# Two-layer transformer trunk with attention, retention, dense and expert feed-forward layers

A Trainium2 kernel in raw Bass, and a series of changes to it. Each change is traced through the code, then its result is given.

The kernel runs 256 tokens through two layers that mix attention and retention; layer 0 is followed by a dense feed-forward stage and layer 1 by routed experts, in one or two passes over eight experts. DMA streams the weights into the 11-slot ring `raw`. ScalarE copies each 1024-column piece into a high part in `w_hi` (6 slots), and VectorE, or GpSimd for every fourth piece, writes the remainder to `w_lo` (3 slots), so that TensorE can sum three kinds of product per piece in PSUM. The counters `hi_made`, `lo_vec`, `lo_pool` and `piece_used` order makers and users of these slots. In the expert loop TensorE gathers the chosen tokens through `pick` into banks 2 and 3, and spreads each expert's output back through `put`.

## The inputs

The reference program's inputs, by name, type and shape:

~~~text
x: float32 [1, 256, 1024]
ln_mix: float32 [2, 1024]
w_in: float32 [2, 1024, 2304]
w_out: float32 [2, 1024, 1024]
rel_bias_table: float32 [32, 8]
sinks: float32 [2, 8]
ln_ffn: float32 [2, 1024]
ffn_w_gate: float32 [1, 1024, 2816]
ffn_w_up: float32 [1, 1024, 2816]
ffn_w_down: float32 [1, 2816, 1024]
router_w: float32 [1, 1024, 8]
exp_w_gate: float32 [1, 8, 1024, 2816]
exp_w_up: float32 [1, 8, 1024, 2816]
exp_w_down: float32 [1, 8, 2816, 1024]
ln_final: float32 [1024]
~~~

## The kernel

This version passes the check below. Parts that the changes do not touch are left out, as marked.

~~~python
from contextlib import ExitStack
import numpy as np
import concourse.bass as bass
from concourse import mybir
F32 = mybir.dt.float32
F32R = mybir.dt.float32r
I32 = mybir.dt.int32
ALU = mybir.AluOpType
ACT = mybir.ActivationFunctionType
AX = mybir.AxisListType.X
P = 128
SEQ, D_MODEL, DEPTH = 256, 1024, 2
TT = SEQ // P
DK = D_MODEL // P
CHUNK, HEAD_DIM = 64, 64
NCH = SEQ // CHUNK
ATT_HEADS, KV_HEADS = 8, 2
PAIRS = ATT_HEADS // 2
RET_HEADS, RET_V = 4, 128
D_ATT = ATT_HEADS * HEAD_DIM
D_IN = 2304
COL_K, COL_V = 512, 640
COL_RQ, COL_RV, COL_RG = 768, 1280, 1792
N_BUCKETS, MAX_DISTANCE = 32, 128
D_FF = 2816
N_EXPERTS = 8
EPS = 1e-6
NEG = -1e30
REL = 192
UNIT = 2048
PIECE = UNIT // 2
RING = 11
HIGHS, LOWS = 6, 3
IN_N = 256
IN_UNITS = D_IN // IN_N
OUT_UNITS = DK // 2
FC = 256
NJ = D_FF // FC
FT = D_FF // P
GU_UNITS = 2 * NJ
DOWN_UNITS = FT // 2
FFN_UNITS = GU_UNITS + DOWN_UNITS
FFN_PIECES = 2 * FFN_UNITS
GU_PIECES = 2 * GU_UNITS
MIX_UNITS = IN_UNITS + OUT_UNITS
MIX_PIECES = 2 * MIX_UNITS
FRONT_UNITS = 2 * MIX_UNITS + FFN_UNITS
FRONT_PIECES = 2 * FRONT_UNITS
IN_PIECES = 2 * IN_UNITS
PROB_TURN, RET_TURN, ATT_OUT, RET_OUT, YR_TURN = 12, 13, 14, 17, 20
RET_SCORE = {15: (0, 1), 16: (2, 3)}
SPREAD_BANKS = (4, 5, 2, 3)
C_ID, C_IOTA, C_TRI, C_ONE, C_DEC = 0, 128, 256, 384, 512
C_COS = C_DEC + RET_HEADS * 256
C_SIN = C_COS + TT * 64
C_RANK = C_SIN + TT * 64
C_FOLD = C_RANK + TT * N_EXPERTS
C_ALL = C_FOLD + N_EXPERTS
CHOSEN = 1000.0
def by_pool(p):
    return p % 4 == 3
def lows(p, first=0):
    if p < first:
        done = [-sum(by_pool(q) == b for q in range(p + 1, first)) for b in (False, True)]
    else:
        done = [sum(by_pool(q) == b for q in range(first, p + 1)) for b in (False, True)]
    return done
def constants():
# ... lines 69 to 74 left out
    c[0:2 * N_EXPERTS, C_FOLD:C_FOLD + N_EXPERTS] = np.tile(np.eye(N_EXPERTS), (2, 1))
# ... lines 76 to 82 left out
    sign = np.tile([-1.0, 1.0], 32)
# ... lines 84 to 89 left out
def bucket_rows():
    rel = np.arange(REL) - 127
    half = N_BUCKETS // 2
    exact = half // 2
    dist = np.abs(rel)
    ratio = np.log(np.maximum(dist, 1).astype(np.float32) / np.float32(exact)).astype(np.float32)
    large = exact + (ratio / np.float32(np.log(MAX_DISTANCE / exact)) * np.float32(half - exact)).astype(np.int32)
    bucket = np.where(rel > 0, half, 0) + np.where(dist < exact, dist, np.minimum(large, half - 1))
    return (np.arange(N_BUCKETS)[:, None] == bucket[None, :]).astype(np.float32)
class Chain:
    def __init__(self, eng, sem):
        self.eng, self.sem, self.n = eng, sem, 0
    def __call__(self, ins):
        self.n += 1
        ins.then_inc(self.sem, 1)
        self.eng.wait_ge(self.sem, self.n)
    def also(self, ins):
        self.n += 1
        ins.then_inc(self.sem, 1)
def trunk(nc, x, ln_mix, w_in, w_out, rel_bias_table, sinks, ln_ffn, ffn_w_gate, ffn_w_up, ffn_w_down,
          router_w, exp_w_gate, exp_w_up, exp_w_down, ln_final, consts, buckets, out):
    with ExitStack() as ctx:
        def sb(name, shape, dt=F32):
            return ctx.enter_context(nc.sbuf_tensor(name, shape, dt))
        def sem(name):
            return ctx.enter_context(nc.semaphore(name))
# ... lines 116 to 138 left out
        posx = sb("posx", [P, TT, 17])
        gatex = sb("gatex", [P, TT, 17])
        rstd_e = sb("rstd_e", [P, 1])
        table_first = sb("table_first", [P, 1])
        passes_i = sb("passes_i", [P, 1], I32)
        rw_sb = sb("rw_sb", [P, DK, N_EXPERTS])
        rw_parts = sb("rw_parts", [P, DK, 2 * N_EXPERTS], F32R)
        arena = sb("arena", [P, 48640 // 4])
        base_of = nc.sbuf_base - 48640
        def at(name, offset, shape, dt=F32):
            return nc.alloc_sbuf_tensor_at(name, shape, dt, offset=base_of + offset)
# ... lines 150 to 186 left out
        psum = ctx.enter_context(nc.psum_tensor("psum", [P, 8, 512], F32))
        def bank(b):
            return psum[:, b, :]
        def turned(n, k):
            b = ((0, 1, 4, 5) if n == 2 else (0, 1, 2, 3))[k // 2]
            return psum[:, b, (k % 2) * SEQ:(k % 2 + 1) * SEQ]
        def gain_of(n, k):
            col = ((n % 2) * DEPTH + n // 2) * DK + k
            return gain_col[:, col:col + 1]
        def proj_bank(layer, u, t):
            return 4 + (2 * u + t + 2 * layer) % 4
        def xg_lo(t, k):
            return (aT_hi, aT_lo)[t][:, k, P:2 * P]
        ident = cst[:, C_ID:C_ID + P]
# ... lines 201 to 203 left out
        skew = nc.dram_tensor("skew", [ATT_HEADS, 64, REL], F32, kind="Internal").ap()
# ... lines 205 to 251 left out
        def landed_by(kind):
            return 32 if kind == "gu" else 16
# ... lines 254 to 264 left out
        def wait_lows(eng, p, lead=(0, 0), first=0):
            b = by_pool(p)
            eng.wait_ge((lo_vec, lo_pool)[b], lead[b] + lows(p, first)[b])
        assert FRONT_PIECES % 4 == FFN_PIECES % 4 and FFN_UNITS % RING == 0
        assert FFN_PIECES % HIGHS == 0 and FFN_PIECES % LOWS == 0
        def high_slot(p):
            return w_hi[:, (p - FRONT_PIECES) % HIGHS, :]
        def low_slot(p):
            return w_lo[:, (p - FRONT_PIECES) % LOWS, :]
        def raw_piece(slot, half):
            return raw[:, slot, half * PIECE:(half + 1) * PIECE]
        def high_part(act, p):
            if p >= FRONT_PIECES:
                return
            if p % 2 == 0:
                act.wait_ge(raw_landed[(p // 2) % RING], front_landed[p // 2])
            if p >= HIGHS:
                act.wait_ge(piece_used, p - HIGHS + 1)
            nc.scalar.activation(high_slot(p), raw_piece((p // 2) % RING, p % 2), ACT.Copy).then_inc(hi_made, 1)
        def low_part(eng, p, pool):
            if p >= FRONT_PIECES or by_pool(p) != pool:
                return
            eng.wait_ge(hi_made, p + 1)
            if p >= LOWS:
                eng.wait_ge(piece_used, p - LOWS + 1)
            eng.tensor_tensor(low_slot(p), raw_piece((p // 2) % RING, p % 2),
                              high_slot(p).bitcast(F32), ALU.subtract).then_inc((lo_vec, lo_pool)[pool], 1)
        def high_part_e(act, i, q):
            if q >= FFN_PIECES:
                return
            slot = e_slot[q // 2]
            if q % 2 == 0:
                act.wait_ge(raw_landed[slot], e_total[slot] * i + (front_total[slot] + e_landed[q // 2]))
            act.wait_ge(piece_used, FFN_PIECES * i + (FRONT_PIECES + q - HIGHS + 1))
            nc.scalar.activation(w_hi[:, q % HIGHS, :], raw_piece(slot, q % 2), ACT.Copy).then_inc(hi_made, 1)
        def low_part_e(eng, i, q, pool):
            if q >= FFN_PIECES or by_pool(q) != pool:
                return
            eng.wait_ge(hi_made, FFN_PIECES * i + (FRONT_PIECES + q + 1))
            eng.wait_ge(piece_used, FFN_PIECES * i + (FRONT_PIECES + q - LOWS + 1))
            eng.tensor_tensor(w_lo[:, q % LOWS, :], raw_piece(e_slot[q // 2], q % 2),
                              w_hi[:, q % HIGHS, :].bitcast(F32), ALU.subtract).then_inc((lo_vec, lo_pool)[pool], 1)
        block = ctx.enter_context(nc.Block())
        @block.sync
        def _(sp):
            def load(kind, slot, u, gate, up, down):
                if kind == "gu":
                    j, half = u // 2, u % 2
                    dst = raw[:, slot, :].rearrange("p (k g n) -> p k g n", k=4, g=2)
                    for g, w in enumerate((gate, up)):
                        src = w[half * 4 * P:(half + 1) * 4 * P, j * FC:(j + 1) * FC]
                        sp.dma_start(dst[:, :, g, :], src.rearrange("(k p) n -> p k n", p=P)).then_inc(raw_landed[slot], 16)
                else:
                    dst = raw[:, slot, :].rearrange("p (k n) -> p k n", k=2)
                    src = down[u * 2 * P:(u + 1) * 2 * P, :]
                    sp.dma_start(dst, src.rearrange("(k p) n -> p k n", p=P)).then_inc(raw_landed[slot], 16)
            def load_x(h):
                cols = slice(512 * h, 512 * (h + 1))
                sp.dma_start(x_sb[:, :, cols], x[0, :, cols].rearrange("(t p) d -> p t d", p=P)).then_inc(x_landed[h], 16)
# ... lines 324 to 350 left out
            def load_expert(i, e):
                for m in range(FFN_UNITS):
# ... lines 353 to 364 left out
                    if m < GU_UNITS:
                        j, hf = m // 2, m % 2
                        dst = raw[:, slot, :].rearrange("p (k g n) -> p k g n", k=4, g=2)
                        for g, w in enumerate((exp_w_gate, exp_w_up)):
                            src = w[0, bass.ds(e, 1), hf * 4 * P:(hf + 1) * 4 * P, j * FC:(j + 1) * FC]
                            sp.dma_start(dst[:, :, g, :], src.rearrange("e (k p) n -> p (e k) n", p=P)).then_inc(raw_landed[slot], 16)
                    else:
                        u = m - GU_UNITS
                        dst = raw[:, slot, :].rearrange("p (k n) -> p k n", k=2)
                        src = exp_w_down[0, bass.ds(e, 1), u * 2 * P:(u + 1) * 2 * P, :]
                        sp.dma_start(dst, src.rearrange("e (k p) n -> p (e k) n", p=P)).then_inc(raw_landed[slot], 16)
            with sp.Fori(0, N_EXPERTS) as i:
                load_expert(i, i)
# ... lines 378 to 389 left out
        def _(pool):
            pool.dma_start(sink_all[:], sinks.rearrange("l h -> (l h)").partition_broadcast(P)).then_inc(sinks_landed, 16)
            pool.dma_start(rw_sb[:], router_w[0].rearrange("(k p) e -> p k e", p=P)).then_inc(rw_landed, 16)
            def rope(layer, part):
                u = 3 + part
                pool.wait_ge(proj_act, IN_UNITS * layer + u + 1)
# ... lines 396 to 399 left out
                for t in range(TT):
# ... lines 401 to 404 left out
                    sin = cst[:, C_SIN + 64 * t:C_SIN + 64 * (t + 1)].unsqueeze(1).to_broadcast([P, 4, 64])
                    pool.tensor_tensor(dst, src, cos, ALU.mult).then_inc(pool_links, 1)
                    pool.tensor_tensor(tmp[:, :, 0::2], src[:, :, 1::2], sin[:, :, 0::2], ALU.mult).then_inc(pool_links, 1)
                    pool.tensor_tensor(tmp[:, :, 1::2], src[:, :, 0::2], sin[:, :, 1::2], ALU.mult).then_inc(pool_links, 1)
                    done = TT * (2 * layer + part) + t + 1
                    pool.wait_ge(pool_links, 3 * done)
                    pool.tensor_tensor(dst, dst, tmp, ALU.add).then_inc(roped, 1)
                    pool.wait_ge(roped, done)
            low = lambda p: low_part(pool, p, True)
# ... lines 414 to 416 left out
            for layer in range(DEPTH):
                for s in range(MIX_PIECES):
# ... lines 419 to 426 left out
                    if layer == 1 and s == RET_OUT:
                        pool.wait_ge(att_done, 2)
                        pool.dma_start(gain[:], ln_ffn[1].partition_broadcast(P)).then_inc(gain_landed, 16)
                    low(first + s + LOWS)
                first += MIX_PIECES
                if layer == 0:
                    for s in range(FFN_PIECES):
                        low(first + s + LOWS)
                    first += FFN_PIECES
            pool.wait_ge(gain_landed, 16)
            pool.wait_ge(x_added, 12)
            for t in range(TT):
                pool.tensor_tensor(xg[:, t, :], x_sb[:, t, :], gain[:], ALU.mult).then_inc(xg_made, 1)
            pool.wait_ge(router_done, 1)
            for t in range(TT):
                pool.wait_ge(xg_hi_made, t + 1)
                pool.tensor_tensor((aT_hi, aT_lo)[t][:, :, P:2 * P], xg[:, t, :].rearrange("p (k d) -> p k d", d=P),
                                   xg_hi[:, t, :].bitcast(F32).rearrange("p (k d) -> p k d", d=P), ALU.subtract).then_inc(xg_lo_made, 1)
            pool.wait_ge(xg_made, TT)
            pool.dma_start(gain[:], ln_final.partition_broadcast(P)).then_inc(gain_landed, 16)
            pool.wait_ge(route_ready, 1)
            n = pool.value_load(passes_i[0:1, 0:1], min_val=1, max_val=2)
            with pool.Fori(0, n * N_EXPERTS) as i:
# ... lines 450 to 452 left out
        def _(act):
# ... lines 454 to 457 left out
            def norm_squares(n):
                if n == 0:
                    for h in range(2):
                        act.wait_ge(x_landed[h], 16)
                elif n < 4:
                    act.wait_ge(x_added, 4 * n)
                for t in range(TT):
                    nc.scalar.activation(squares[:, t, :], x_sb[:, t, :], ACT.Square,
                                         accum_out=ssum[:, t:t + 1]).then_inc(squared, 1)
            def norm_root(n):
                act.wait_ge(var_made, n + 1)
                nc.scalar.activation(rstd[:, 1, :], rstd[:, 0, :], ACT.Sqrt).then_inc(root_made, 1)
            def turned_high(n, tiles=range(DK)):
                for k in tiles:
                    if k % 2 == 0:
                        act.wait_ge(h_turned, 4 * n + k // 2 + 1)
                    nc.scalar.activation(aT_hi[:, k, :], turned(n, k), ACT.Copy, scale=gain_of(n, k)).then_inc(h_hi, 1)
# ... lines 475 to 478 left out
            for layer in range(DEPTH):
                n = 2 * layer
                turned_high(n, range(4))
                high(0 if layer == 0 else first - 1 + HIGHS)
                turned_high(n, range(4, DK))
                if layer == 0:
                    high(1)
# ... lines 486 to 493 left out
                for s in range(MIX_PIECES):
                    if s < IN_PIECES and s % 2 == 1:
                        u = s // 2
                        act.wait_ge(rstd_made, n + 1)
                        act.wait_ge(piece_used, first + 2 * u + 2)
                        if u == COL_K // IN_N:
                            keys = psum[:, proj_bank(layer, u, 0), 0:128].rearrange("p (h d) -> p h d", h=KV_HEADS)
                            for twice in range(2):
                                nc.scalar.activation(k_twice[:, 0, :, twice, :], keys, ACT.Copy,
                                                     scale=rstd[:, 2, 0:1]).then_inc(k_doubled, 1)
                        nc.scalar.activation(proj[:, 0, u * IN_N:(u + 1) * IN_N], psum[:, proj_bank(layer, u, 0), 0:IN_N],
                                             ACT.Copy, scale=rstd[:, 2, 0:1]).then_inc(proj_act, 1)
                    if s == 6:
                        act.wait_ge(qk_turned, layer + 1)
                        nc.scalar.activation(q_att[:, :, 0:P], bank(0).rearrange("p (k t) -> p k t", k=4), ACT.Copy).then_inc(qk_ready, 1)
                        nc.scalar.activation(k_att[:], bank(2).rearrange("p (k t) -> p k t", k=2), ACT.Copy).then_inc(qk_ready, 1)
                    if s == 8:
                        act.wait_ge(max_ready, layer + 1)
                        for c in range(NCH):
                            for p in range(PAIRS):
                                col = c * PAIRS + p
                                nc.scalar.activation(score[:, c, p, :], score[:, c, p, :], ACT.Exp, bias=nmax[:, col:col + 1],
                                                     accum_out=psums[:, col:col + 1]).then_inc(exp_done, 1)
                        nc.scalar.activation(esink[:], esink[:], ACT.Exp).then_inc(exp_done, 1)
                    if s == PROB_TURN:
                        for c in (0, 1):
                            act.wait_ge(prob_turned, NCH * layer + c + 1)
                            nc.scalar.activation(probT[:, c, :], bank(c), ACT.Copy).then_inc(probT_act, 1)
                    if s == RET_TURN:
# ... lines 523 to 530 left out
                    if layer == 0 and s == 21:
                        act.wait_ge(rw_landed, 16)
                        nc.scalar.activation(rw_parts[:, :, 0:N_EXPERTS], rw_sb[:], ACT.Copy).then_inc(rw_split, 1)
                    if s == 9:
                        high(first + 8 + HIGHS)
                    if s not in (8, MIX_PIECES - 1):
                        high(first + s + HIGHS)
                    if s == 17:
                        act.wait_ge(proj_act, IN_UNITS * (layer + 1))
                        act.wait_ge(proj_vec, IN_UNITS * (layer + 1))
                        for t in range(TT):
                            g = proj[:, t, COL_RG:COL_RG + 512]
                            nc.scalar.activation(g, g, ACT.Silu).then_inc(swished, 1)
                        act.wait_ge(r_out, TT * (layer + 1))
                        for t in range(TT):
                            nc.scalar.activation(o_sq[:, t, :], bank(2 + t), ACT.Square).then_inc(r_squared, 1)
                    if s == 18:
                        act.wait_ge(rvar_made, layer + 1)
                        nc.scalar.activation(rroot[:], rvar[:], ACT.Sqrt).then_inc(rroot_made, 1)
                    if s == YR_TURN:
                        act.wait_ge(yr_turned, layer + 1)
                        for t in range(TT):
                            nc.scalar.activation(aT_hi[:, 4:8, t * P:(t + 1) * P], bank(t).rearrange("p (k t) -> p k t", k=4),
                                                 ACT.Copy).then_inc(yr_hi, 1)
                first += MIX_PIECES
                n = 2 * layer + 1
                turned_high(n, range(4))
                high(first - 1 + HIGHS)
                turned_high(n, range(4, DK))
                if layer == 1:
                    break
                norm_squares(n)
                norm_root(n)
                def dense_high(j):
                    act.wait_ge(hid_turned, j + 1)
                    nc.scalar.activation(hdT_hi[:, 2 * j:2 * j + 2, :], bank(4 + j % 2).rearrange("p (k t) -> p k t", k=2),
                                         ACT.Copy).then_inc(hidT_hi, 1)
                for s in range(FFN_PIECES):
                    j = s // 4
                    if s < GU_PIECES and s % 4 == 3:
                        act.wait_ge(rstd_made, n + 1)
                        for t in range(TT):
                            act.wait_ge(piece_used, first + 4 * j + 4)
                            if j >= 1:
                                act.wait_ge(hid_turned, j)
                            nc.scalar.activation(hid_d[:, t, :], psum[:, (2 * j + t) % 4, 0:FC], ACT.Silu,
                                                 scale=rstd[:, 2, t:t + 1]).then_inc(gate_made, 1)
                    if s % 4 == 1 and 1 <= j <= NJ:
                        dense_high(j - 1)
                    if s < FFN_PIECES - 1:
                        high(first + s + HIGHS)
                first += FFN_PIECES
            norm_squares(3)
            norm_root(3)
            for t in range(TT):
                act.wait_ge(xg_made, t + 1)
                nc.scalar.activation(xg_hi[:, t, :], xg[:, t, :], ACT.Copy).then_inc(xg_hi_made, 1)
            act.wait_ge(gap_made, 1)
            nc.scalar.activation(rc[4][:], rc[3][:], ACT.Exp).then_inc(e2_made, 1)
            act.wait_ge(route_ready, 1)
            n_pass = act.value_load(passes_i[0:1, 0:1], min_val=1, max_val=2)
            def gather_high(i):
                act.wait_ge(gathered, i + 1)
                for b in range(2):
                    ins = nc.scalar.activation(aT_hi[:, 4 * b:4 * b + 4, 0:P], bank(2 + b).rearrange("p (k t) -> p k t", k=4), ACT.Copy)
                    ins.then_inc(g_hi, 1)
            def output_high(i):
                act.wait_ge(piece_used, FFN_PIECES * i + FRONT_PIECES)
                for b in range(2):
                    nc.scalar.activation(oe_hi[:, 512 * b:512 * (b + 1)], bank(6 + b), ACT.Copy).then_inc(oe_hi_made, 1)
            with act.Fori(0, n_pass * N_EXPERTS) as i:
                nc.scalar.activation(table_first[:], ssum[:, 0:1], ACT.Silu)
                for q in range(HIGHS):
                    if q == 2:
                        gather_high(i)
                    if q == HIGHS - 1:
                        act.wait_ge(banks_cleared, 1)
                        output_high(i)
                    high_part_e(act, i, q)
                for q in range(FFN_PIECES):
                    j = q // 4
                    if q < GU_PIECES and q % 4 == 3:
                        act.wait_ge(piece_used, FFN_PIECES * i + (FRONT_PIECES + 4 * j + 4))
                        if j == 0:
                            act.wait_ge(rstd_e_made, i + 1)
                        if j >= 2:
                            act.wait_ge(e_turned, NJ * i + (j - 1))
                        nc.scalar.activation(hid_e[:, j % 2, :], psum[:, j % 2, 0:FC], ACT.Silu, scale=rstd_e[:]).then_inc(e_gate, 1)
                    if q % 4 == 1 and 1 <= j <= NJ:
                        act.wait_ge(e_turned, NJ * i + j)
                        nc.scalar.activation(heT_hi[:, 2 * (j - 1):2 * j, :], psum[:, 4 + (j - 1) % 2, 0:256].rearrange("p (k t) -> p k t", k=2),
                                             ACT.Copy).then_inc(e_hi, 1)
                    if q == 9:
                        act.wait_ge(pick_turned, i + 1)
                        nc.scalar.activation(put[:], psum[:, 2, 0:TT * P], ACT.Copy).then_inc(put_ready, 1)
                    high_part_e(act, i, q + HIGHS)
            output_high(n_pass * N_EXPERTS)
            nc.scalar.activation(table_first[:], rstd[:, 0, 0:1], ACT.Sqrt)
            for t in range(TT):
                act.wait_ge(x_added, n_pass * (4 * N_EXPERTS) + (16 + 2 * (t - 1)))
                nc.scalar.activation(squares[:, t, :], x_sb[:, t, :], ACT.Square, accum_out=ssum[:, t:t + 1]).then_inc(squared, 1)
            for t in range(TT):
                act.wait_ge(var_made, 5 + t)
                nc.scalar.activation(rstd[:, 1, t:t + 1], rstd[:, 0, t:t + 1], ACT.Sqrt).then_inc(root_made, 1)
        @block.vector
        def _(dve):
            link = Chain(dve, vec_links)
            low = lambda p: low_part(dve, p, False)
            def factor(var, root, scratch, fac):
                link(dve.reciprocal(fac, root))
                link(dve.tensor_tensor(scratch, fac, fac, ALU.mult))
                link(dve.tensor_tensor(scratch, scratch, var, ALU.mult))
                link(dve.tensor_scalar(scratch, scratch, -0.5, 1.5, ALU.mult, ALU.add))
                return dve.tensor_tensor(fac, fac, scratch, ALU.mult)
            def norm_var(n):
                dve.wait_ge(squared, TT * (n + 1))
                dve.tensor_scalar(rstd[:, 0, :], ssum[:], 1.0 / D_MODEL, EPS, ALU.mult, ALU.add).then_inc(var_made, 1)
            def norm_factor(n):
                dve.wait_ge(root_made, n + 1)
                factor(rstd[:, 0, :], rstd[:, 1, :], newton[:, 0, 0:2], rstd[:, 2, :]).then_inc(rstd_made, 1)
                dve.wait_ge(rstd_made, n + 1)
            def turned_low(n, tiles=range(DK)):
                for k in tiles:
                    dve.wait_ge(h_hi, DK * n + (k | 1) + 1)
                    dve.scalar_tensor_tensor(out=aT_lo[:, k, :], in0=turned(n, k), scalar=gain_of(n, k), in1=aT_hi[:, k, :].bitcast(F32),
                                             op0=ALU.mult, op1=ALU.subtract).then_inc(h_lo, 1)
            def add_to_x(n, banks, last):
                for half in range(2):
                    for t in range(TT):
                        if 2 * half + t < 3:
                            dve.wait_ge(product_out, 3 * n + 2 * half + t + 1)
                        else:
                            dve.wait_ge(piece_used, last + 1)
                        xs = x_sb[:, t, 512 * half:512 * (half + 1)]
                        dve.tensor_tensor(xs, bank(banks[2 * t + half]), xs, ALU.add).then_inc(x_added, 1)
            dve.wait_ge(t_landed, 32)
            dve.tensor_copy(table_rows[:], table_sb[:].unsqueeze(2).to_broadcast([N_BUCKETS, ATT_HEADS, 64])).then_inc(rows_ready, 1)
            dve.wait_ge(gain_ready, 1)
            first = 0
            for layer in range(DEPTH):
                n = 2 * layer
                turned_low(n, range(4))
                low(0 if layer == 0 else first - 1 + LOWS)
                turned_low(n, range(4, DK))
                if layer == 0:
                    low(1)
# ... lines 677 to 684 left out
                for s in range(MIX_PIECES):
                    if s < IN_PIECES and s % 2 == 1:
                        u = s // 2
                        dve.wait_ge(rstd_made, n + 1)
                        dve.wait_ge(piece_used, first + 2 * u + 2)
                        if u == COL_K // IN_N:
                            keys = psum[:, proj_bank(layer, u, 1), 0:128].rearrange("p (h d) -> p h d", h=KV_HEADS)
                            for twice in range(2):
                                dve.tensor_scalar(k_twice[:, 1, :, twice, :], keys, rstd[:, 2, 1:2], None, ALU.mult).then_inc(k_doubled, 1)
                        dve.tensor_scalar(proj[:, 1, u * IN_N:(u + 1) * IN_N], psum[:, proj_bank(layer, u, 1), 0:IN_N],
                                          rstd[:, 2, 1:2], None, ALU.mult).then_inc(proj_vec, 1)
                    if layer == 0 and s == 21:
                        dve.wait_ge(rw_split, 1)
# ... lines 698 to 706 left out
                    if s == 7:
                        dve.wait_ge(bias_landed, 32)
                        dve.wait_ge(pad_ready, layer + 1)
                        for c in range(NCH):
                            lo = 64 if c == 0 else 0
                            dve.wait_ge(scored, NCH * layer + c + 1)
                            link(dve.scalar_tensor_tensor(
                                out=score[:, c, :, lo:128], in0=bank(c).rearrange("p (k s) -> p k s", k=PAIRS)[:, :, lo:128],
# ... lines 715 to 730 left out
                    if s == PROB_TURN:
                        for c in (2, 3):
                            dve.wait_ge(prob_turned, NCH * layer + c + 1)
                            dve.tensor_copy(probT[:, c, :], bank(c)).then_inc(probT_vec, 1)
                    if s == RET_TURN:
# ... lines 736 to 746 left out
                            ya = slice(t * P, (t + 1) * P)
                            dve.tensor_tensor(aT_lo[:, 0:4, ya], bank(t).rearrange("p (k t) -> p k t", k=4),
                                              aT_hi[:, 0:4, ya].bitcast(F32), ALU.subtract).then_inc(ya_lo, 1)
                    if s < MIX_PIECES - 1:
                        low(first + s + LOWS)
                    if s == 17:
                        for t in range(TT):
                            dve.wait_ge(r_squared, TT * layer + t + 1)
                            link(dve.tensor_reduce(rsum[:, 4 * t:4 * t + 4], o_sq[:, t, :].rearrange("p (h e) -> p h e", e=RET_V), AX, ALU.add))
                        dve.tensor_scalar(rvar[:], rsum[:], 1.0 / RET_V, EPS, ALU.mult, ALU.add).then_inc(rvar_made, 1)
                        dve.wait_ge(swished, TT * (layer + 1))
                        for t in range(TT):
# ... lines 759 to 772 left out
                                              aT_hi[:, 4:8, yr].bitcast(F32), ALU.subtract).then_inc(yr_lo, 1)
                first += MIX_PIECES
                add_to_x(2 * layer, (4, 5, 6, 7), first - 1)
                turned_low(2 * layer + 1, range(4))
                low(first - 1 + LOWS)
                turned_low(2 * layer + 1, range(4, DK))
                if layer == 1:
                    break
                n = 1
                norm_var(n)
                norm_factor(n)
                for s in range(FFN_PIECES):
# ... lines 785 to 792 left out
                        cols = slice(2 * (j - 1), 2 * j)
                        dve.tensor_tensor(hdT_lo[:, cols, :], bank(4 + (j - 1) % 2).rearrange("p (k t) -> p k t", k=2),
                                          hdT_hi[:, cols, :].bitcast(F32), ALU.subtract).then_inc(hidT_lo, 1)
                    if s < FFN_PIECES - 1:
                        low(first + s + LOWS)
                first += FFN_PIECES
                add_to_x(1, (6, 7, 2, 3), first - 1)
            link.also(dve.memset(mask3[:, 2 * N_EXPERTS:], 0.0))
            link.also(dve.memset(posx[:, :, 16:17], -1.0))
            link(dve.memset(gatex[:, :, 0:1], 0.0))
            dve.wait_ge(router_done, 1)
# ... lines 804 to 811 left out
            def wide(c):
                return c.unsqueeze(2).to_broadcast([P, TT, N_EXPERTS])
            def first_largest(values, top, hot):
                link(dve.tensor_reduce(top, values, AX, ALU.max))
                link(dve.tensor_tensor(tmp, values, wide(top), ALU.is_equal))
                link(dve.tensor_tensor(tmp, tmp, order, ALU.mult))
                link(dve.tensor_reduce(col, tmp, AX, ALU.max))
                link(dve.tensor_tensor(hot, tmp, wide(col), ALU.is_equal))
            first_largest(lg, top1, hot1)
            link(dve.scalar_tensor_tensor(out=rest, in0=hot1, scalar=-3e38, in1=lg, op0=ALU.mult, op1=ALU.add))
            first_largest(rest, top2, hot2)
            dve.tensor_tensor(mask, hot1, hot2, ALU.add).then_inc(mask_made, 1)
            link.also(dve.tensor_tensor(diff, top2, top1, ALU.subtract))
            norm_factor(3)
            dve.tensor_tensor(gap, diff, rstd[:, 2, :], ALU.mult).then_inc(gap_made, 1)
            dve.wait_ge(mask_made, 1)
            dve.wait_ge(ranked, 1)
# ... lines 829 to 831 left out
            def mark_slots(i):
                for t in range(TT):
                    slot = posx[:, t, i:i + 1] if isinstance(i, int) else posx[:, t, bass.ds(i, 1)]
                    dve.tensor_scalar(pick[:, t, :], iota, slot, None, ALU.is_equal).then_inc(picked, 1)
            def gather_low(i):
                for b in range(2):
                    dve.wait_ge(g_hi, 2 * i + (b + 1))
                    dve.tensor_tensor(aT_lo[:, 4 * b:4 * b + 4, 0:P], bank(2 + b).rearrange("p (k t) -> p k t", k=4),
                                      aT_hi[:, 4 * b:4 * b + 4, 0:P].bitcast(F32), ALU.subtract).then_inc(g_lo, 1)
            def rstd_low(i):
                dve.wait_ge(gathered, i + 1)
                dve.tensor_copy(rstd_e[:], psum[:, 5, 300:301]).then_inc(rstd_e_made, 1)
            def output_low(i):
                for b in range(2):
                    dve.wait_ge(oe_hi_made, 2 * i + (b + 1))
                    cols = slice(512 * b, 512 * (b + 1))
                    dve.tensor_tensor(oe_lo[:, cols], bank(6 + b), oe_hi[:, cols].bitcast(F32), ALU.subtract).then_inc(oe_lo_made, 1)
            def add_output(i):
                dve.wait_ge(x_added, 4 * i + 12)
                for t in range(TT):
                    for half in range(2):
                        dve.wait_ge(spread, 4 * i + (2 * t + half + 1))
                        xs = x_sb[:, t, 512 * half:512 * (half + 1)]
                        dve.scalar_tensor_tensor(out=xs, in0=bank(SPREAD_BANKS[2 * t + half]), scalar=gatex[:, t, bass.ds(i, 1)], in1=xs,
                                                 op0=ALU.mult, op1=ALU.add).then_inc(x_added, 1)
            mark_slots(0)
            link.also(dve.tensor_scalar(posx[:, :, 8:16], posx[:, :, 0:8], -float(P), None, ALU.add))
# ... lines 859 to 865 left out
            link(dve.tensor_tensor(tmp, hot2, wide(part2), ALU.mult))
            for r in range(2):
                link.also(dve.tensor_tensor(gatex[:, :, 8 * r + 1:8 * r + 9], gates, tmp, ALU.add))
            for b in range(2):
                dve.memset(oe_hi[:, 512 * b:512 * (b + 1)].bitcast(F32), 0.0).then_inc(put_cleared, 1)
            dve.memset(put[:].bitcast(F32), 0.0).then_inc(put_cleared, 1)
            dve.wait_ge(route_ready, 1)
            n_pass = dve.value_load(passes_i[0:1, 0:1], min_val=1, max_val=2)
            with dve.Fori(0, n_pass * N_EXPERTS) as i:
                rstd_low(i)
                gather_low(i)
                for q in range(LOWS):
                    low_part_e(dve, i, q, False)
                output_low(i)
                for q in range(FFN_PIECES):
                    j = q // 4
                    if q == 2:
                        add_output(i)
                    if q < GU_PIECES and q % 4 == 3:
                        dve.wait_ge(e_gate, NJ * i + (j + 1))
# ... lines 886 to 892 left out
                    if q == 48:
                        dve.wait_ge(pick_turned, i + 1)
                        mark_slots(i + 1)
                    low_part_e(dve, i, q + LOWS, False)
            turns = n_pass * N_EXPERTS
            output_low(turns)
            add_output(turns)
            dve.wait_ge(x_added, n_pass * (4 * N_EXPERTS) + 16)
            dve.wait_ge(gain_landed, 32)
            for t in range(TT):
                one = slice(t, t + 1)
                dve.wait_ge(squared, 4 * TT + t + 1)
                dve.tensor_scalar(rstd[:, 0, one], ssum[:, one], 1.0 / D_MODEL, EPS, ALU.mult, ALU.add).then_inc(var_made, 1)
                dve.wait_ge(root_made, 5 + t)
                factor(rstd[:, 0, one], rstd[:, 1, one], newton[:, 0, one], rstd[:, 2, one]).then_inc(rstd_made, 1)
                dve.wait_ge(rstd_made, 5 + t)
                dve.scalar_tensor_tensor(out=y[:, t, :], in0=x_sb[:, t, :], scalar=rstd[:, 2, one], in1=gain[:],
                                         op0=ALU.mult, op1=ALU.mult).then_inc(out_made, 1)
        @block.tensor
        def _(pe):
            def turn(dst, src):
                return pe.matmul(dst, src, ident, is_transpose=True, start=True, stop=True, skip_group_check=True)
            def mm(dst, a, b, start, stop):
                return pe.matmul(dst, a, b, start=start, stop=stop, skip_group_check=True)
            def turn_h(n):
                for half in range(2):
# ... lines 919 to 927 left out
                    if n == 0 and half == 0:
                        pe.wait_ge(g_landed, 32)
                        pe.matmul(psum[:, 7, 2 * REL:2 * REL + 4 * DK], gain_rows[:], ident[0:4 * DK, 0:4 * DK], is_transpose=True,
                                  start=True, stop=True, skip_group_check=True).then_inc(gain_turned, 1)
            def piece(p, products, i=None, each=False):
                r = p if i is not None else p - FRONT_PIECES
                high, low = w_hi[:, r % HIGHS, :], w_lo[:, r % LOWS, :]
                if i is None:
                    pe.wait_ge(hi_made, p + 1)
                else:
                    pe.wait_ge(hi_made, FFN_PIECES * i + (FRONT_PIECES + p + 1))
                for dst, hi, lo, cols, start, stop in products:
                    mm(dst, hi, high[:, cols], start, False)
                    mm(dst, lo, high[:, cols], False, False)
                if i is None:
                    wait_lows(pe, p)
                else:
                    b = by_pool(p)
                    pe.wait_ge((lo_vec, lo_pool)[b], lows_e[b] * i + (lows_front[b] + lows(p)[b]))
                for n, (dst, hi, lo, cols, start, stop) in enumerate(products):
                    ins = mm(dst, hi, low[:, cols], False, stop)
                    if each and n < len(products) - 1:
                        ins.then_inc(product_out, 1)
                ins.then_inc(piece_used, 1)
# ... lines 952 to 1136 left out
            mm(psum[:, 5, 8:24], ones, mask3[:, 0:16], False, False)
            mm(psum[:, 5, 16:24], ones, mask3[:, 0:8], False, True).then_inc(ranked, 1)
            def gather(count):
                pe.wait_ge(picked, count)
                for t in range(TT):
                    mm(psum[:, 5, 300:301], pick[:, t, :].bitcast(F32), rstd[:, 2, t:t + 1], t == 0, t == TT - 1)
                for part in range(2):
                    for k in range(DK):
                        dst = psum[:, 2 + k // 4, (k % 4) * P:(k % 4 + 1) * P]
                        for t in range(TT):
                            tokens = xg_lo(t, k) if part else xg_hi[:, t, k * P:(k + 1) * P]
                            first_one, last_one = part == t == k % 4 == 0, part == t == 1 and k % 4 == 3
                            ins = mm(dst, tokens, pick[:, t, :], first_one, last_one)
                    if part == 0:
                        pe.wait_ge(xg_lo_made, TT)
                ins.then_inc(gathered, 1)
            def spread_out(i):
                pe.wait_ge(oe_hi_made, 2 * i + 2)
                pe.wait_ge(oe_lo_made, 2 * i + 2)
                for t in range(TT):
                    for half in range(2):
                        cols = slice(512 * half, 512 * (half + 1))
                        b = SPREAD_BANKS[2 * t + half]
                        mm(bank(b), put[:, t * P:(t + 1) * P], oe_hi[:, cols], True, False)
                        mm(bank(b), put[:, t * P:(t + 1) * P], oe_lo[:, cols], False, True).then_inc(spread, 1)
            pe.wait_ge(rstd_made, 4)
            pe.wait_ge(xg_hi_made, TT)
            gather(2)
            pe.wait_ge(put_cleared, 3)
            for b in range(2):
                ins = mm(bank(6 + b), put[:, 0:P], oe_hi[:, 512 * b:512 * (b + 1)], True, True)
            ins.then_inc(banks_cleared, 1)
            pe.wait_ge(route_ready, 1)
            n_pass = pe.value_load(passes_i[0:1, 0:1], min_val=1, max_val=2)
            with pe.Fori(0, n_pass * N_EXPERTS) as i:
                pe.wait_ge(g_hi, 2 * i + 2)
                pe.wait_ge(g_lo, 2 * i + 2)
                for q in range(FFN_PIECES):
# ... lines 1175 to 1191 left out
                            prods.append((bank(6 + half), heT_hi[:, ft, :], heT_lo[:, ft, :],
                                          slice(512 * half, 512 * (half + 1)), ft == 0, ft == FT - 1))
                        piece(q, prods, i=i)
                    if q == 2:
                        spread_out(i)
                    if q % 4 == 1 and 1 <= j <= NJ:
                        pe.wait_ge(e_hid, NJ * i + j)
# ... lines 1199 to 1216 left out
_INS = ["x", "ln_mix", "w_in", "w_out", "rel_bias_table", "sinks", "ln_ffn", "ffn_w_gate", "ffn_w_up", "ffn_w_down",
        "router_w", "exp_w_gate", "exp_w_up", "exp_w_down", "ln_final"]
def kernel(**inputs):
    import concourse.bacc as bacc
    from concourse.bass_utils import run_bass_kernel_spmd
    nc = bacc.Bacc("TRN2", target_bir_lowering=False, num_devices=1)
    arrays = {f"in_{name}": np.ascontiguousarray(inputs[name]) for name in _INS}
    arrays["const_tables"] = constants()
    arrays["const_buckets"] = bucket_rows()
    args = [nc.dram_tensor(name, a.shape, mybir.dt.from_np(a.dtype), kind="ExternalInput").ap() for name, a in arrays.items()]
    out = nc.dram_tensor("out", (1, SEQ, D_MODEL), F32, kind="ExternalOutput").ap()
    trunk(nc, *args, out)
    r = run_bass_kernel_spmd(nc, [arrays], core_ids=[0])
    return r.results[0]["out"]
~~~

## The check

Each version is built for the chip and then run in the instruction-level simulator with its race detector on. The run must end, and the outputs must be finite and agree with the reference within bounds. A version can fail by a data race (a PSUM bank conflict among them), a semaphore race, a deadlock, NaN or inf, wrong values, a read of memory that it has not written, or a refusal by the build. The simulator fills memory that was never written with NaN and refuses most reads of bytes that still belong to an earlier tile.

## Change 1, to the kernel above

~~~diff
--- before.py
+++ after.py
@@ -479,7 +479,8 @@
             for layer in range(DEPTH):
                 n = 2 * layer
                 turned_high(n, range(4))
-                high(0 if layer == 0 else first - 1 + HIGHS)
+                if layer == 0:
+                    high(0)
                 turned_high(n, range(4, DK))
                 if layer == 0:
                     high(1)
@@ -533,7 +534,7 @@
                         nc.scalar.activation(rw_parts[:, :, 0:N_EXPERTS], rw_sb[:], ACT.Copy).then_inc(rw_split, 1)
                     if s == 9:
                         high(first + 8 + HIGHS)
-                    if s not in (8, MIX_PIECES - 1):
+                    if s != 8:
                         high(first + s + HIGHS)
                     if s == 17:
                         act.wait_ge(proj_act, IN_UNITS * (layer + 1))
@@ -554,9 +555,7 @@
                                                  ACT.Copy).then_inc(yr_hi, 1)
                 first += MIX_PIECES
                 n = 2 * layer + 1
-                turned_high(n, range(4))
-                high(first - 1 + HIGHS)
-                turned_high(n, range(4, DK))
+                turned_high(n)
                 if layer == 1:
                     break
                 norm_squares(n)
@@ -577,8 +576,7 @@
                                                  scale=rstd[:, 2, t:t + 1]).then_inc(gate_made, 1)
                     if s % 4 == 1 and 1 <= j <= NJ:
                         dense_high(j - 1)
-                    if s < FFN_PIECES - 1:
-                        high(first + s + HIGHS)
+                    high(first + s + HIGHS)
                 first += FFN_PIECES
             norm_squares(3)
             norm_root(3)
@@ -670,7 +668,8 @@
             for layer in range(DEPTH):
                 n = 2 * layer
                 turned_low(n, range(4))
-                low(0 if layer == 0 else first - 1 + LOWS)
+                if layer == 0:
+                    low(0)
                 turned_low(n, range(4, DK))
                 if layer == 0:
                     low(1)
@@ -747,8 +746,7 @@
                             ya = slice(t * P, (t + 1) * P)
                             dve.tensor_tensor(aT_lo[:, 0:4, ya], bank(t).rearrange("p (k t) -> p k t", k=4),
                                               aT_hi[:, 0:4, ya].bitcast(F32), ALU.subtract).then_inc(ya_lo, 1)
-                    if s < MIX_PIECES - 1:
-                        low(first + s + LOWS)
+                    low(first + s + LOWS)
                     if s == 17:
                         for t in range(TT):
                             dve.wait_ge(r_squared, TT * layer + t + 1)
@@ -773,9 +771,7 @@
                                               aT_hi[:, 4:8, yr].bitcast(F32), ALU.subtract).then_inc(yr_lo, 1)
                 first += MIX_PIECES
                 add_to_x(2 * layer, (4, 5, 6, 7), first - 1)
-                turned_low(2 * layer + 1, range(4))
-                low(first - 1 + LOWS)
-                turned_low(2 * layer + 1, range(4, DK))
+                turned_low(2 * layer + 1)
                 if layer == 1:
                     break
                 n = 1
@@ -793,8 +789,7 @@
                         cols = slice(2 * (j - 1), 2 * j)
                         dve.tensor_tensor(hdT_lo[:, cols, :], bank(4 + (j - 1) % 2).rearrange("p (k t) -> p k t", k=2),
                                           hdT_hi[:, cols, :].bitcast(F32), ALU.subtract).then_inc(hidT_lo, 1)
-                    if s < FFN_PIECES - 1:
-                        low(first + s + LOWS)
+                    low(first + s + LOWS)
                 first += FFN_PIECES
                 add_to_x(1, (6, 7, 2, 3), first - 1)
             link.also(dve.memset(mask3[:, 2 * N_EXPERTS:], 0.0))
@@ -1140,15 +1135,11 @@
                 pe.wait_ge(picked, count)
                 for t in range(TT):
                     mm(psum[:, 5, 300:301], pick[:, t, :].bitcast(F32), rstd[:, 2, t:t + 1], t == 0, t == TT - 1)
-                for part in range(2):
-                    for k in range(DK):
-                        dst = psum[:, 2 + k // 4, (k % 4) * P:(k % 4 + 1) * P]
-                        for t in range(TT):
-                            tokens = xg_lo(t, k) if part else xg_hi[:, t, k * P:(k + 1) * P]
-                            first_one, last_one = part == t == k % 4 == 0, part == t == 1 and k % 4 == 3
-                            ins = mm(dst, tokens, pick[:, t, :], first_one, last_one)
-                    if part == 0:
-                        pe.wait_ge(xg_lo_made, TT)
+                for k in range(DK):
+                    dst = psum[:, 2 + k // 4, (k % 4) * P:(k % 4 + 1) * P]
+                    for t in range(TT):
+                        mm(dst, xg_hi[:, t, k * P:(k + 1) * P], pick[:, t, :], t == 0, False)
+                        ins = mm(dst, xg_lo(t, k), pick[:, t, :], False, t == TT - 1)
                 ins.then_inc(gathered, 1)
             def spread_out(i):
                 pe.wait_ge(oe_hi_made, 2 * i + 2)
@@ -1160,7 +1151,7 @@
                         mm(bank(b), put[:, t * P:(t + 1) * P], oe_hi[:, cols], True, False)
                         mm(bank(b), put[:, t * P:(t + 1) * P], oe_lo[:, cols], False, True).then_inc(spread, 1)
             pe.wait_ge(rstd_made, 4)
-            pe.wait_ge(xg_hi_made, TT)
+            pe.wait_ge(xg_lo_made, TT)
             gather(2)
             pe.wait_ge(put_cleared, 3)
             for b in range(2):
~~~

The last high and low part of each stage now follows its own piece, turned_high and turned_low run unbroken there, and gather takes the xg_hi and xg_lo products of each k together. Two things are to be checked: whether every start flag in gather leaves the unfinished sums of its bank intact, and whether each front piece is split exactly once with no circular wait through piece_used.

In `gather`, k = 0 to 3 fill the four 128-column ranges of bank 2, and k = 4 to 7 those of bank 3. For one k four products follow each other: xg_hi with start, xg_lo, xg_hi, xg_lo. The Trainium skill's page "PSUM — Partial Sum Buffer" states that a start clears the has_written bits of the whole bank and leaves the data. When k = 1 clears bank 2, the sum of k = 0 is already complete, so nothing is lost. `pe.wait_ge(xg_lo_made, TT)` also covers xg_hi, because GpSimd waits for `xg_hi_made` before each low part.

ScalarE's loops now call pieces 6–31, 32–97 and 98 onwards, and the low loops 3–28, 29–94 and 95 onwards; calls from 118 up return. The calls with `first - 1` are gone, so no piece repeats or drops out.

`high(31)` and `low(28)` wait for `piece_used` 26; piece 25 had its high at s == 19 and its low at s == 22. `high(97)` and `low(94)` wait for 92; piece 91 had its parts at s == 59 and s == 62. These moved waits all point backwards.

Verdict: it passes the check.

Result: the version passed the check.

## Change 2, on top of change 1

~~~diff
--- before.py
+++ after.py
@@ -508,13 +508,14 @@
                         act.wait_ge(qk_turned, layer + 1)
                         nc.scalar.activation(q_att[:, :, 0:P], bank(0).rearrange("p (k t) -> p k t", k=4), ACT.Copy).then_inc(qk_ready, 1)
                         nc.scalar.activation(k_att[:], bank(2).rearrange("p (k t) -> p k t", k=2), ACT.Copy).then_inc(qk_ready, 1)
-                    if s == 8:
+                    if s in (8, 9):
                         act.wait_ge(max_ready, layer + 1)
-                        for c in range(NCH):
+                        for c in (0, 1) if s == 8 else (2, 3):
                             for p in range(PAIRS):
                                 col = c * PAIRS + p
                                 nc.scalar.activation(score[:, c, p, :], score[:, c, p, :], ACT.Exp, bias=nmax[:, col:col + 1],
                                                      accum_out=psums[:, col:col + 1]).then_inc(exp_done, 1)
+                    if s == 9:
                         nc.scalar.activation(esink[:], esink[:], ACT.Exp).then_inc(exp_done, 1)
                     if s == PROB_TURN:
                         for c in (0, 1):
@@ -532,10 +533,7 @@
                     if layer == 0 and s == 21:
                         act.wait_ge(rw_landed, 16)
                         nc.scalar.activation(rw_parts[:, :, 0:N_EXPERTS], rw_sb[:], ACT.Copy).then_inc(rw_split, 1)
-                    if s == 9:
-                        high(first + 8 + HIGHS)
-                    if s != 8:
-                        high(first + s + HIGHS)
+                    high(first + s + HIGHS)
                     if s == 17:
                         act.wait_ge(proj_act, IN_UNITS * (layer + 1))
                         act.wait_ge(proj_vec, IN_UNITS * (layer + 1))
@@ -596,13 +594,13 @@
                 act.wait_ge(piece_used, FFN_PIECES * i + FRONT_PIECES)
                 for b in range(2):
                     nc.scalar.activation(oe_hi[:, 512 * b:512 * (b + 1)], bank(6 + b), ACT.Copy).then_inc(oe_hi_made, 1)
+            act.wait_ge(banks_cleared, 1)
             with act.Fori(0, n_pass * N_EXPERTS) as i:
                 nc.scalar.activation(table_first[:], ssum[:, 0:1], ACT.Silu)
                 for q in range(HIGHS):
                     if q == 2:
                         gather_high(i)
                     if q == HIGHS - 1:
-                        act.wait_ge(banks_cleared, 1)
                         output_high(i)
                     high_part_e(act, i, q)
                 for q in range(FFN_PIECES):
@@ -867,14 +865,15 @@
             dve.wait_ge(route_ready, 1)
             n_pass = dve.value_load(passes_i[0:1, 0:1], min_val=1, max_val=2)
             with dve.Fori(0, n_pass * N_EXPERTS) as i:
-                rstd_low(i)
-                gather_low(i)
                 for q in range(LOWS):
+                    if q == 2:
+                        rstd_low(i)
+                        gather_low(i)
                     low_part_e(dve, i, q, False)
                 output_low(i)
                 for q in range(FFN_PIECES):
                     j = q // 4
-                    if q == 2:
+                    if q == 1:
                         add_output(i)
                     if q < GU_PIECES and q % 4 == 3:
                         dve.wait_ge(e_gate, NJ * i + (j + 1))
@@ -1183,7 +1182,7 @@
                             prods.append((bank(6 + half), heT_hi[:, ft, :], heT_lo[:, ft, :],
                                           slice(512 * half, 512 * (half + 1)), ft == 0, ft == FT - 1))
                         piece(q, prods, i=i)
-                    if q == 2:
+                    if q == 1:
                         spread_out(i)
                     if q % 4 == 1 and 1 <= j <= NJ:
                         pe.wait_ge(e_hid, NJ * i + j)
~~~

The exponentials are split between s == 8 and s == 9, the banks_cleared wait precedes the loop, gather_low follows two low parts, and spread_out and add_output move to q == 1. Two things are to be checked: whether no work needed to raise oe_lo_made and spread waits behind spread_out or add_output, and whether exp_done can reach its count with half the exponentials behind piece 9.

In trip i ScalarE's highs 0 to 5 wait for `piece_used` from 66i + 113 to 66i + 118, and `output_high(i)` for 66i + 118: all pieces of earlier trips. VectorE runs lows 0 and 1, `gather_low(i)`, low 2 (also 66i + 118) and `output_low(i)`; ScalarE's `gather_high(i)` stands after highs 0 and 1. So `oe_lo_made` reaches 2i + 2 with no piece of trip i used. TensorE passes pieces 0 and 1, whose lows exist, and `spread_out(i)` raises `spread` to 4i + 4. `add_output(i)` stands ahead of VectorE's low 4, so it holds back none of lows 0 to 2, and piece 3 is GpSimd's. Banks 2 and 3 may be overwritten, because TensorE waited for `g_hi` and `g_lo` at 2i + 2.

Per layer `exp_done` gains 16 + 1. At s == 9 ScalarE first waits for `piece_used` at first + 10, then runs chunks 2 and 3 and `esink`. Piece first + 9 has its high from s == 3 and its low from VectorE's s == 6, ahead of the score block at s == 7. Turned probabilities are read only from `PROB_TURN` = 12. The count of 17 is reached.

Verdict: it passes the check.

Result: the version passed the check.

## Change 3, to the kernel above

~~~diff
--- before.py
+++ after.py
@@ -1145,8 +1145,7 @@
                         dst = psum[:, 2 + k // 4, (k % 4) * P:(k % 4 + 1) * P]
                         for t in range(TT):
                             tokens = xg_lo(t, k) if part else xg_hi[:, t, k * P:(k + 1) * P]
-                            first_one, last_one = part == t == k % 4 == 0, part == t == 1 and k % 4 == 3
-                            ins = mm(dst, tokens, pick[:, t, :], first_one, last_one)
+                            ins = mm(dst, tokens, pick[:, t, :], part == 0 and t == 0, part == 1 and t == TT - 1)
                     if part == 0:
                         pe.wait_ge(xg_lo_made, TT)
                 ins.then_inc(gathered, 1)
~~~

In gather, each k now sets its start flag on its first xg_hi product and its stop flag on its last xg_lo product, with the loop order unchanged. Two things are to be checked: whether the has_written bits of each k's columns are still set when the xg_lo products arrive, and whether bits left by earlier users of banks 2 and 3 are cleared before the xg_hi products.

Bank 2 holds k = 0 to 3 and bank 3 holds k = 4 to 7, 128 columns each. The loop runs part 0 over all eight k, two xg_hi products each, and only then part 1 with the xg_lo products. `part == 0 and t == 0` puts a start on eight products, four per bank. The Trainium skill's page "PSUM — Partial Sum Buffer" states that a start clears the has_written bits of the whole 2 KiB bank, and that a product without start overwrites where the bit is clear. The start of k = 1 clears the bits of k = 0, and those of k = 2 and k = 3 clear all ranges before them. Only k = 3 and k = 7 leave part 0 with their bits set.

In part 1 the `t == 0` product of k = 0, 1, 2, 4, 5 and 6 therefore overwrites the xg_hi sum, and `t == 1` adds to that remainder.

At the second place k = 0 and k = 4 start the first product in their banks, so older bits are cleared. The loss stands: 768 of 1024 features reach the experts as low remainders, and wrong expert outputs are added to `x_sb`.

Verdict: it gives wrong values.

Result: the version gave wrong values.

~~~text
output 0 (1, 256, 1024): relative error 3.134e-01 (under 2e-2 is asked for); farthest at (0, 222, 413): -1.442976474761963 for 3.110434055328369
~~~

## Change 4, to the kernel above

~~~diff
--- before.py
+++ after.py
@@ -554,9 +554,7 @@
                                                  ACT.Copy).then_inc(yr_hi, 1)
                 first += MIX_PIECES
                 n = 2 * layer + 1
-                turned_high(n, range(4))
-                high(first - 1 + HIGHS)
-                turned_high(n, range(4, DK))
+                turned_high(n)
                 if layer == 1:
                     break
                 norm_squares(n)
@@ -577,8 +575,7 @@
                                                  scale=rstd[:, 2, t:t + 1]).then_inc(gate_made, 1)
                     if s % 4 == 1 and 1 <= j <= NJ:
                         dense_high(j - 1)
-                    if s < FFN_PIECES - 1:
-                        high(first + s + HIGHS)
+                    high(first + s + HIGHS)
                 first += FFN_PIECES
             norm_squares(3)
             norm_root(3)
~~~

On ScalarE, turned_high after the mix stage becomes one unbroken call without a high part inside it, and the feed-forward loop calls high for its last step too. Two things are to be checked: whether piece first + MIX_PIECES - 1 + HIGHS of layer 0 is still written to w_hi, and whether the piece that opens layer 1 raises hi_made only once.

After the mix stage of layer 0 first is 26, and the removed `high(first - 1 + HIGHS)` was piece 31. The mix loop still has `if s not in (8, MIX_PIECES - 1)`, which skips s == 25, and the feed-forward loop begins at piece 32. Piece 31 is never written; `high(32)` raises `hi_made` to 32, and TensorE multiplies by what piece 25 left in slot 3 of `w_hi`. Every access there stays ordered, and GpSimd's low of piece 31 subtracts that same stale slot, so most of the error cancels; this fault costs accuracy and raises no race.

At s == 65 the feed-forward loop calls `high(26 + 65 + 6)`, piece 97. Layer 1 still opens with `high(0 if layer == 0 else first - 1 + HIGHS)`; first is 92, so piece 97 is written again. Both copies go to slot 3 and both wait for `piece_used` 92. Between them stand four `turned_high` copies that wait on `h_turned`; VectorE's last low before its adds to x, piece 93, waits for `hi_made` 94, which `high(94)` supplies now that one count is missing. Nothing orders the second write after the first, so a data race on `w_hi` ends the run. That pair alone writes equal bytes and would not harm a chip.

Verdict: it fails with a data race.

Result: the version failed with a data race.

~~~text
RaceCondition: Single-core race (core 0)
WRITE(w_hi) without proper synchronization with prior op WRITE(w_hi) which is Activation instruction #201, but this WRITE is only synchronized with Activation instructions through #198.
Prior Instruction I-1849 : ACT Activation wait:S[piece_used]>=92 out=[dt.float32r@w_hi_set+3072:[[6144, 128], [1, 1024]]] in=[dt.float32@raw_set+9216:[[22528, 128], [1, 1024]], 0, 1, 0] func=ActivationFunctionType.Copy  update:S[hi_made]++1
Current Instruction I-1857 : ACT Activation wait:S[piece_used]>=92 out=[dt.float32r@w_hi_set+3072:[[6144, 128], [1, 1024]]] in=[dt.float32@raw_set+9216:[[22528, 128], [1, 1024]], 0, 1, 0] func=ActivationFunctionType.Copy  update:S[hi_made]++1
~~~

## Change 5, to the kernel above

~~~diff
--- before.py
+++ after.py
@@ -747,8 +747,7 @@
                             ya = slice(t * P, (t + 1) * P)
                             dve.tensor_tensor(aT_lo[:, 0:4, ya], bank(t).rearrange("p (k t) -> p k t", k=4),
                                               aT_hi[:, 0:4, ya].bitcast(F32), ALU.subtract).then_inc(ya_lo, 1)
-                    if s < MIX_PIECES - 1:
-                        low(first + s + LOWS)
+                    low(first + s + LOWS)
                     if s == 17:
                         for t in range(TT):
                             dve.wait_ge(r_squared, TT * layer + t + 1)
@@ -773,9 +772,7 @@
                                               aT_hi[:, 4:8, yr].bitcast(F32), ALU.subtract).then_inc(yr_lo, 1)
                 first += MIX_PIECES
                 add_to_x(2 * layer, (4, 5, 6, 7), first - 1)
-                turned_low(2 * layer + 1, range(4))
-                low(first - 1 + LOWS)
-                turned_low(2 * layer + 1, range(4, DK))
+                turned_low(2 * layer + 1)
                 if layer == 1:
                     break
                 n = 1
@@ -793,10 +790,12 @@
                         cols = slice(2 * (j - 1), 2 * j)
                         dve.tensor_tensor(hdT_lo[:, cols, :], bank(4 + (j - 1) % 2).rearrange("p (k t) -> p k t", k=2),
                                           hdT_hi[:, cols, :].bitcast(F32), ALU.subtract).then_inc(hidT_lo, 1)
-                    if s < FFN_PIECES - 1:
-                        low(first + s + LOWS)
+                    low(first + s + LOWS)
                 first += FFN_PIECES
                 add_to_x(1, (6, 7, 2, 3), first - 1)
+            for b in range(2):
+                dve.memset(oe_hi[:, 512 * b:512 * (b + 1)].bitcast(F32), 0.0).then_inc(put_cleared, 1)
+            dve.memset(put[:].bitcast(F32), 0.0).then_inc(put_cleared, 1)
             link.also(dve.memset(mask3[:, 2 * N_EXPERTS:], 0.0))
             link.also(dve.memset(posx[:, :, 16:17], -1.0))
             link(dve.memset(gatex[:, :, 0:1], 0.0))
~~~

On VectorE, the last low part of each stage moves into its loop, turned_low after the mix stage runs unbroken, and memsets of oe_hi and put are added ahead of the routing work. Two things are to be checked: whether lo_vec counts every front piece once, the one around layer 1's start included, and whether put_cleared at 3 means no memset of oe_hi or put remains.

At s == 65 of the feed-forward loop first is 26, and `low(first + s + LOWS)` is piece 94; 94 % 4 == 2 makes it VectorE's. Layer 1 still opens with `low(0 if layer == 0 else first - 1 + LOWS)`, and with first at 92 this is piece 94 again. Pieces 0 to 94 contain 72 for VectorE, so the first copy raises `lo_vec` to 72 and the repeat to 73.

Both copies read slot 3 of `raw`, where unit 47 lies (47 % 11 == 3); unit 58 takes that slot next. For unit 47, `wait_lows` computes 72 on `lo_vec` and 24 on `lo_pool`. The first copy supplies the 72. GpSimd's low of piece 95 waits for `piece_used` 93, and piece 92 asks `lo_vec` for only 70. Neither count covers the repeat, so the DMA may overwrite `raw` while the second subtract reads it: a data race.

At the second place six memsets now raise `put_cleared`, and TensorE's wait for 3 passes with three to come. That race on `oe_hi` lies in the routing work after both layers, so the one on `raw` is met first.

Verdict: it fails with a data race.

Result: the version failed with a data race.

~~~text
RaceCondition: Single-core race (core 0)
WRITE(raw) without proper synchronization with prior op READ(raw) which is DVE instruction #209, but this WRITE is only synchronized with DVE instructions through #208. The current op is SDMA packets on HWDGE queue of SP (qSPDynamicHW) engines 0,1,2,3,4,5,6,7,8,9,10,11,12,13,14,15 (#88 on engine 0).
Prior Instruction I-2953 : DVE TensorTensor wait:S[piece_used]>=92 out=[dt.float32r@w_lo_set:[[3072, 128], [1, 1024]]] in=[dt.float32@raw_set+6144:[[22528, 128], [1, 1024]], dt.float32@w_hi_set:[[6144, 128], [1, 1024]]] op=AluOpType.subtract  update:S[lo_vec]++1
[cut]
~~~

## Change 6, on top of change 2

~~~diff
--- before.py
+++ after.py
@@ -139,7 +139,7 @@
         posx = sb("posx", [P, TT, 17])
         gatex = sb("gatex", [P, TT, 17])
         rstd_e = sb("rstd_e", [P, 1])
-        table_first = sb("table_first", [P, 1])
+        silu_first = sb("silu_first", [P, 1])
         passes_i = sb("passes_i", [P, 1], I32)
         rw_sb = sb("rw_sb", [P, DK, N_EXPERTS])
         rw_parts = sb("rw_parts", [P, DK, 2 * N_EXPERTS], F32R)
@@ -508,14 +508,13 @@
                         act.wait_ge(qk_turned, layer + 1)
                         nc.scalar.activation(q_att[:, :, 0:P], bank(0).rearrange("p (k t) -> p k t", k=4), ACT.Copy).then_inc(qk_ready, 1)
                         nc.scalar.activation(k_att[:], bank(2).rearrange("p (k t) -> p k t", k=2), ACT.Copy).then_inc(qk_ready, 1)
-                    if s in (8, 9):
+                    if s == 8:
                         act.wait_ge(max_ready, layer + 1)
-                        for c in (0, 1) if s == 8 else (2, 3):
+                        for c in range(NCH):
                             for p in range(PAIRS):
                                 col = c * PAIRS + p
                                 nc.scalar.activation(score[:, c, p, :], score[:, c, p, :], ACT.Exp, bias=nmax[:, col:col + 1],
                                                      accum_out=psums[:, col:col + 1]).then_inc(exp_done, 1)
-                    if s == 9:
                         nc.scalar.activation(esink[:], esink[:], ACT.Exp).then_inc(exp_done, 1)
                     if s == PROB_TURN:
                         for c in (0, 1):
@@ -585,8 +584,8 @@
             nc.scalar.activation(rc[4][:], rc[3][:], ACT.Exp).then_inc(e2_made, 1)
             act.wait_ge(route_ready, 1)
             n_pass = act.value_load(passes_i[0:1, 0:1], min_val=1, max_val=2)
-            def gather_high(i):
-                act.wait_ge(gathered, i + 1)
+            def gather_high(count):
+                act.wait_ge(gathered, count)
                 for b in range(2):
                     ins = nc.scalar.activation(aT_hi[:, 4 * b:4 * b + 4, 0:P], bank(2 + b).rearrange("p (k t) -> p k t", k=4), ACT.Copy)
                     ins.then_inc(g_hi, 1)
@@ -594,15 +593,14 @@
                 act.wait_ge(piece_used, FFN_PIECES * i + FRONT_PIECES)
                 for b in range(2):
                     nc.scalar.activation(oe_hi[:, 512 * b:512 * (b + 1)], bank(6 + b), ACT.Copy).then_inc(oe_hi_made, 1)
+            gather_high(1)
             act.wait_ge(banks_cleared, 1)
             with act.Fori(0, n_pass * N_EXPERTS) as i:
-                nc.scalar.activation(table_first[:], ssum[:, 0:1], ACT.Silu)
-                for q in range(HIGHS):
-                    if q == 2:
-                        gather_high(i)
-                    if q == HIGHS - 1:
-                        output_high(i)
+                for q in range(HIGHS - 1):
                     high_part_e(act, i, q)
+                output_high(i)
+                high_part_e(act, i, HIGHS - 1)
+                nc.scalar.activation(silu_first[:], ssum[:, 0:1], ACT.Silu)
                 for q in range(FFN_PIECES):
                     j = q // 4
                     if q < GU_PIECES and q % 4 == 3:
@@ -619,15 +617,14 @@
                     if q == 9:
                         act.wait_ge(pick_turned, i + 1)
                         nc.scalar.activation(put[:], psum[:, 2, 0:TT * P], ACT.Copy).then_inc(put_ready, 1)
+                    if q == 56:
+                        gather_high(i + 2)
                     high_part_e(act, i, q + HIGHS)
             output_high(n_pass * N_EXPERTS)
-            nc.scalar.activation(table_first[:], rstd[:, 0, 0:1], ACT.Sqrt)
             for t in range(TT):
                 act.wait_ge(x_added, n_pass * (4 * N_EXPERTS) + (16 + 2 * (t - 1)))
                 nc.scalar.activation(squares[:, t, :], x_sb[:, t, :], ACT.Square, accum_out=ssum[:, t:t + 1]).then_inc(squared, 1)
-            for t in range(TT):
-                act.wait_ge(var_made, 5 + t)
-                nc.scalar.activation(rstd[:, 1, t:t + 1], rstd[:, 0, t:t + 1], ACT.Sqrt).then_inc(root_made, 1)
+            norm_root(4)
         @block.vector
         def _(dve):
             link = Chain(dve, vec_links)
@@ -790,6 +787,9 @@
                     low(first + s + LOWS)
                 first += FFN_PIECES
                 add_to_x(1, (6, 7, 2, 3), first - 1)
+            for b in range(2):
+                dve.memset(oe_hi[:, 512 * b:512 * (b + 1)].bitcast(F32), 0.0).then_inc(put_cleared, 1)
+            dve.memset(put[:].bitcast(F32), 0.0).then_inc(put_cleared, 1)
             link.also(dve.memset(mask3[:, 2 * N_EXPERTS:], 0.0))
             link.also(dve.memset(posx[:, :, 16:17], -1.0))
             link(dve.memset(gatex[:, :, 0:1], 0.0))
@@ -1149,13 +1149,13 @@
                         b = SPREAD_BANKS[2 * t + half]
                         mm(bank(b), put[:, t * P:(t + 1) * P], oe_hi[:, cols], True, False)
                         mm(bank(b), put[:, t * P:(t + 1) * P], oe_lo[:, cols], False, True).then_inc(spread, 1)
-            pe.wait_ge(rstd_made, 4)
-            pe.wait_ge(xg_lo_made, TT)
-            gather(2)
             pe.wait_ge(put_cleared, 3)
             for b in range(2):
                 ins = mm(bank(6 + b), put[:, 0:P], oe_hi[:, 512 * b:512 * (b + 1)], True, True)
             ins.then_inc(banks_cleared, 1)
+            pe.wait_ge(rstd_made, 4)
+            pe.wait_ge(xg_lo_made, TT)
+            gather(2)
             pe.wait_ge(route_ready, 1)
             n_pass = pe.value_load(passes_i[0:1, 0:1], min_val=1, max_val=2)
             with pe.Fori(0, n_pass * N_EXPERTS) as i:
~~~

gather_high moves before the loop and to q == 56, the exponentials rejoin at s == 8, earlier memsets of oe_hi and put are added, banks are cleared before gather(2), and norm_root(4) takes the final roots. Two things are to be checked: whether var_made and root_made counts still match on both engines, and whether put_cleared at 3 means no memset of oe_hi or put remains.

Before the final norm `var_made` and `root_made` stand at 4. `norm_root(4)` waits for `var_made` 5 and raises `root_made` once, to 5. VectorE still works per t: for t = 0 it raises `var_made` to 5 and waits for `root_made` 5, for t = 1 it raises 6 and waits for 6. No sixth root comes, so VectorE would stop there. That point lies behind the expert loop.

`put_cleared` is raised by three memsets after `add_to_x(1, (6, 7, 2, 3), first - 1)`, and again by the three that remain after the `gatex` writes. TensorE's `pe.wait_ge(put_cleared, 3)` passes on the early ones, and its next products read `oe_hi` and `put`. VectorE's `dve.wait_ge(ranked, 1)` covers TensorE only up to the matmul just before these products, and `banks_cleared`, raised behind them, is awaited by ScalarE. VectorE's later memset of `oe_hi` is thus unordered against the first product's read.

This stands ahead of `dve.Fori`, so the data race on `oe_hi` is met before the missing root. The memset puts zeros over zeros, so this pair alone would change no value on a chip.

Verdict: it fails with a data race.

Result: the version failed with a data race.

~~~text
RaceCondition: Single-core race (core 0)
WRITE(oe_hi_96) without proper synchronization with prior op READ(oe_hi_96) which is PE instruction #2239, but this WRITE is only synchronized with PE instructions through #2238.
Prior Instruction I-6414 :  PE Matmult wait:S[put_cleared]>=3 out=[dt.float32@psum_set+3072:[[4096, 128], [1, 512]]] in=[dt.float32r@oe_hi_96_set:[[1024, 128], [1, 512]], dt.float32r@put_95_set:[[256, 128], [1, 128]]] start_tensor_calc=True stop_tensor_calc=True tile_size=(128, 128) tile_position=(0, 0) 
Current Instruction I-3240 : DVE Memset out=[dt.float32@oe_hi_96_set:[[1024, 128], [1, 512]]] mode=Const constant=0  update:S[put_cleared]++1
~~~

## Change 7, on top of change 2

~~~diff
--- before.py
+++ after.py
@@ -508,14 +508,13 @@
                         act.wait_ge(qk_turned, layer + 1)
                         nc.scalar.activation(q_att[:, :, 0:P], bank(0).rearrange("p (k t) -> p k t", k=4), ACT.Copy).then_inc(qk_ready, 1)
                         nc.scalar.activation(k_att[:], bank(2).rearrange("p (k t) -> p k t", k=2), ACT.Copy).then_inc(qk_ready, 1)
-                    if s in (8, 9):
+                    if s == 8:
                         act.wait_ge(max_ready, layer + 1)
-                        for c in (0, 1) if s == 8 else (2, 3):
+                        for c in range(NCH):
                             for p in range(PAIRS):
                                 col = c * PAIRS + p
                                 nc.scalar.activation(score[:, c, p, :], score[:, c, p, :], ACT.Exp, bias=nmax[:, col:col + 1],
                                                      accum_out=psums[:, col:col + 1]).then_inc(exp_done, 1)
-                    if s == 9:
                         nc.scalar.activation(esink[:], esink[:], ACT.Exp).then_inc(exp_done, 1)
                     if s == PROB_TURN:
                         for c in (0, 1):
~~~

All four chunks' exponentials, and the esink one, run again at s == 8, ahead of that step's high part, in place of the split over s == 8 and s == 9. Two things are to be checked: whether nothing that raises max_ready needs the piece made by high(first + 8 + HIGHS), and whether exp_done still increments in the order its waiters count on.

`high(first + 8 + HIGHS)` makes piece first + 14, whose low is VectorE's at s == 11. By the end of s == 7 ScalarE has issued highs up to first + 13. VectorE's score block at s == 7 waits on `bias_landed`, `pad_ready` and `scored`; the lows issued before it end at first + 9, and the projections evacuated by then, up to u = 3, need pieces up to first + 7. The `q_att` and `k_att` copies stand at ScalarE's s == 6. None of these needs piece first + 14. In the version it starts from, the `max_ready` wait at s == 8 also stands ahead of this high; the nine activations moved in front of it bring no further wait.

The increments of `exp_done` run over c = 0 to 3 with p = 0 to 3 inside, then `esink`: 16 and then 1, or 17 per layer. Splitting the range of c had cut this sequence in two without permuting it, so chunk c still completes at 4c + 4 within its layer. One `max_ready` count, layer + 1, guarded both halves. Chunks 2 and 3 no longer stand behind the wait for `piece_used` at first + 10, so the count depends on fewer events.

Verdict: it passes the check.

Result: the version passed the check.
